# A change to a kernel

A Trainium2 kernel in Tile for eight cores. Each change is traced through the code before it is run; then its result is given, and at the end why.

## The inputs

From the reference program:

~~~python
D_MODEL = 1024
BATCH = 1
SEQ = 2048
DEPTH = 1
D_RNN = D_MODEL
RNN_BLOCKS = 16
RNN_BLOCK = D_RNN // RNN_BLOCKS
CONV_WIDTH = 4
LRU_C = 8.0
N_HEADS = 8
HEAD_DIM = D_MODEL // (2 * N_HEADS)
V_DIM = 2 * HEAD_DIM
D_QK = N_HEADS * 2 * HEAD_DIM
D_ATTN = N_HEADS * V_DIM
Q_BLOCK = 128
SPLIT_SIZES = (D_RNN, D_RNN, D_QK, D_QK, D_ATTN, D_ATTN, 2 * D_MODEL)
D_IN_TOTAL = sum(SPLIT_SIZES)
NORM_EPS = 1e-6
kernel_name = "hawk_diffattn_gated_parallel_block"
_first_inputs = setup_float32
_narrow_inputs = setup_float32
~~~

The reference program's inputs, by name, type and shape, before any split over the cores:

~~~text
x: bfloat16 [1, 2048, 1024]
pre_g: bfloat16 [1, 1024]
post_g: bfloat16 [1, 1024]
w_in: bfloat16 [1, 1024, 8192]
conv_w: bfloat16 [1, 4, 1024]
conv_b: bfloat16 [1, 1024]
lru_wa: bfloat16 [1, 16, 64, 64]
lru_ba: bfloat16 [1, 16, 64]
lru_wx: bfloat16 [1, 16, 64, 64]
lru_bx: bfloat16 [1, 16, 64]
lru_a: bfloat16 [1, 1024]
attn_lq1: bfloat16 [1, 64]
attn_lk1: bfloat16 [1, 64]
attn_lq2: bfloat16 [1, 64]
attn_lk2: bfloat16 [1, 64]
subln_g: bfloat16 [1, 128]
w_br_rnn: bfloat16 [1, 1024, 1024]
w_br_attn: bfloat16 [1, 1024, 1024]
w_out: bfloat16 [1, 1024, 1024]
~~~

## The kernel

This version passes the check below.

~~~python
import concourse.bass as bass
import concourse.tile as tile
from concourse import mybir
from concourse.kernels.custom_comms.mesh import tile_mesh_alltoall_device
from concourse.replica_groups import get_cc_xor_peer_info
ALL = ("core_a", "core_b", "hbm")
F32 = mybir.dt.float32
BF = mybir.dt.bfloat16
ACT = mybir.ActivationFunctionType
ALU = mybir.AluOpType
AX = mybir.AxisListType
GROUPS = [list(range(8))]
EPS = 1e-6
LAM_INIT = 0.2
BOUND = 64.0
THR = (BOUND * 8.0) ** 2
def input_shard_spec():
    return {
        "conv_w": (None, None, ALL),
        "conv_b": (None, ALL),
        "lru_wa": (None, ALL, None, None),
        "lru_wx": (None, ALL, None, None),
        "lru_ba": (None, ALL, None),
        "lru_bx": (None, ALL, None),
        "lru_a": (None, ALL),
    }
def kernel(tc, ins, outs):
    nc = tc.nc
    out = outs[0]
    pid = nc.sync.partition_id()
    V, S, G, T = nc.vector, nc.scalar, nc.gpsimd, nc.tensor
    from contextlib import ExitStack
    with ExitStack() as st:
        cst = st.enter_context(tc.tile_pool(name="cst", bufs=1))
        big = st.enter_context(tc.tile_pool(name="big", bufs=1))
        ov = st.enter_context(tc.tile_pool(name="ov", bufs=1))
        wk = st.enter_context(tc.tile_pool(name="wk", bufs=2))
        sm = st.enter_context(tc.tile_pool(name="sm", bufs=4))
        pp = st.enter_context(tc.tile_pool(name="pp", bufs=2, space=bass.MemoryType.PSUM))
        ps_s = st.enter_context(tc.tile_pool(name="pss", bufs=4, space=bass.MemoryType.PSUM))
        ps_o = st.enter_context(tc.tile_pool(name="pso", bufs=2, space=bass.MemoryType.PSUM))
        ET = mybir.EngineType
        man = ExitStack()
        man.enter_context(tc.manual_schedule(engines={ET.PE, ET.SP, ET.Pool}))
        PIECES = ((0, 0, 2), (0, 2, 4), (0, 4, 8), (1, 0, 4), (1, 4, 8))
        ugs = [ov.tile([128, 8, t1 - t0, 128], BF, name=f"ug{p}{t0}", offset=p * 16384 + t0 * 2048) for p, t0, t1 in PIECES]
        def ug(p, t):
            for (pp_, t0, t1), tile_ in zip(PIECES, ugs):
                if pp_ == p and t0 <= t < t1:
                    return tile_[:, :, t - t0, :]
        wgm = ov.tile([128, 8, 2048], BF, name="wgm", offset=32768)
        wA = ov.tile([128, 8, 6, 128], BF, name="wA", offset=81920)
        xo = big.tile([128, 2, 1024], BF, name="xo")
        for p in range(2):
            nc.sync.dma_start(out=xo[:, p, :], in_=ins["x"][0, bass.ds(pid * 128 + p * 1024, 128), :])
        wv = ins["w_in"].rearrange("o (t p) f -> p (o t) f", p=128)
        def load_wA(part):
            return nc.sync.dma_start(out=wA[:, :, part, :], in_=wv[:, :, bass.ds(pid * 128 + part * 1024, 128)])
        def load_wgm(c):
            c0, c1 = c
            return nc.sync.dma_start(out=wgm[:, :, c0:c1], in_=wv[:, :, 6144 + c0:6144 + c1])
        load_wgm((0, 256))
        load_wA(2)
        load_wA(3)
        wg = cst.tile([128, 2, 128], BF, name="wg")
        V.memset(wg[0:64, :, 64:128], 0.0)
        V.memset(wg[64:128, :, 0:64], 0.0)
        for i, n in enumerate(("lru_wa", "lru_wx")):
            for g in range(2):
                nc.sync.dma_start(out=wg[g * 64:(g + 1) * 64, i, g * 64:(g + 1) * 64], in_=ins[n][0, g])
        lam_in = cst.tile([128, 4, 64], BF, name="lam_in")
        for i, n in enumerate(("attn_lq1", "attn_lk1", "attn_lq2", "attn_lk2")):
            nc.sync.dma_start(out=lam_in[:, i, :], in_=ins[n][0, :].partition_broadcast(128))
        prg = cst.tile([8, 128], BF, name="prg")
        S.dma_start(out=prg[:], in_=ins["pre_g"][0].rearrange("(t p) -> t p", p=128))
        prm = cst.tile([17, 128], BF, name="prm")
        S.dma_start(out=prm[0:4, :], in_=ins["conv_w"][0])
        S.dma_start(out=prm[4:5, :], in_=ins["conv_b"][:, :])
        S.dma_start(out=prm[5:6, :], in_=ins["lru_ba"][0].rearrange("g j -> (g j)").unsqueeze(0))
        ident = cst.tile([128, 128], BF, name="ident")
        G.memset(ident[:], 1.0)
        G.affine_select(out=ident[:], in_=ident[:], pattern=[[-1, 128]], compare_op=ALU.is_equal, fill=0.0, base=0, channel_multiplier=1)
        mhalf = cst.tile([128, 8], F32, name="mhalf")
        G.memset(mhalf[:], -0.5)
        for r0, src in ((6, ins["lru_bx"][0].rearrange("g j -> (g j)").unsqueeze(0)), (7, ins["lru_a"][:, :]),
                        (8, ins["subln_g"][:, :]), (9, ins["post_g"][0].rearrange("(t p) -> t p", p=128))):
            G.dma_start(out=prm[r0:r0 + src.shape[0], :], in_=src)
        def rsqrt(dst, src, n):
            G.tensor_tensor(dst, src, mhalf[:, 0:n], ALU.pow)
        qz = big.tile([128, 2, 2048], BF, name="qz")
        kz = big.tile([128, 2, 2048], BF, name="kz")
        lo, hi = slice(0, 64), slice(64, 128)
        V.memset(kz[hi, 0, :], 0.0)
        V.memset(kz[lo, 1, :], 0.0)
        uo = big.tile([128, 2, 8, 128], BF, name="uo")
        gcol = cst.tile([128, 8], F32, name="gcol")
        ppr = pp.tile([128, 8], BF, tag="p", name="ppr")
        T.transpose(ppr[:], prg[:], ident[0:8, 0:8])
        V.tensor_copy(gcol[:], ppr[:])
        uns = []
        for p in range(2):
            ss = sm.tile([128, 2], F32, tag="ss", name="ss")
            sq = wk.tile([128, 512], BF, tag="xc", name="sq", bufs=1)
            S.activation(sq[:], xo[:, p, 0:512], ACT.Square, accum_out=ss[:, 0:1])
            sq2 = wk.tile([128, 512], BF, tag="th", name="sq2", bufs=1)
            V.scalar_tensor_tensor(sq2[:], xo[:, p, 512:1024], 1.0, xo[:, p, 512:1024], ALU.mult, ALU.mult, accum_out=ss[:, 1:2])
            ms = sm.tile([128, 1], F32, tag="ms", name="ms")
            V.tensor_scalar(ms[:], ss[:, 0:1], ss[:, 1:2], 1024.0 * EPS, ALU.add, ALU.add)
            rs = sm.tile([128, 1], F32, tag="rs", name="rs")
            rsqrt(rs[:], ms[:], 1)
            un = wk.tile([128, 1024], BF, tag="un", name="un")
            for h in range(2):
                V.tensor_scalar(un[:, h * 512:(h + 1) * 512], xo[:, p, h * 512:(h + 1) * 512], rs[:], 32.0, ALU.mult, ALU.mult)
            uns.append(un)
        with tc.collective(replica_groups=GROUPS, shared_outs=[t_[:] for t_ in ugs], sems=len(PIECES), stream="u") as cc:
            incs = []
            for k, (p, t0, t1) in enumerate(PIECES):
                pt = ps_s.tile([128, t1 - t0, 128], BF, tag="s", name="pt")
                for t in range(t0, t1):
                    T.transpose(pt[:, t - t0, :], uns[p][:, t * 128:(t + 1) * 128], ident[:])
                V.tensor_tensor(uo[:, p, t0:t1, :], pt[:], gcol[:, t0:t1].unsqueeze(2).to_broadcast([128, t1 - t0, 128]), ALU.mult)
                incs.append(cc.remote_dma_broadcast_einops(
                    ugs[k][:].rearrange("p r t k -> p r (t k)"), uo[:, p, t0:t1, :].rearrange("p t k -> p (t k)"),
                    remote_sem=cc.sems[k], repeat="R p f -> S p R f"))
            trig = cc.last_trigger.ins.name
            for k in range(len(PIECES)):
                cc.wait_inc(cc.sems[k], incs[k], acquire=[ugs[k][:]])
        late = []
        for f, arg in ((load_wA, 4), (load_wA, 5), (load_wA, 0), (load_wA, 1), (load_wgm, (256, 1024)), (load_wgm, (1024, 2048))):
            ld = f(arg)
            if not late:
                tc.add_manual_dep(ld.ins, trig, mybir.DependencyInfo(mybir.DependencyClass.Sync, mybir.DependencyReason.DATA), reason="loads after the sends")
            late.append(ld)
        xq = cst.tile([64, 2, 1024], BF, name="xq")
        uq = big.tile([128, 8, 2, 64], BF, name="uq")
        for q in range(2):
            nc.sync.dma_start(out=xq[:, q, :], in_=ins["x"][0, bass.ds(pid * 64 + 1024 + q * 512, 64), :])
            for h in range(2):
                nc.sync.dma_start(out=uq[:, h * 4:h * 4 + 4, q, :], in_=ugs[3 + h][:, bass.ds(pid // 2 + q * 4, 1), :, bass.ds(pid % 2 * 64, 64)].squeeze(1))
        post_b = cst.tile([128, 1024], BF, name="post_b")
        nc.sync.dma_start(out=post_b[:], in_=ins["post_g"][0, :].partition_broadcast(128))
        G.memset(qz[hi, 0, :], 0.0)
        G.memset(qz[lo, 1, :], 0.0)
        bones = cst.tile([128, 2], BF, name="bones")
        G.memset(bones[:], 0.0)
        G.memset(bones[0:64, 0:1], 1.0)
        G.memset(bones[64:128, 1:2], 1.0)
        onec = cst.tile([128, 1], BF, name="onec")
        G.memset(onec[:], 1.0)
        xr = big.tile([128, 3 + 2048], BF, name="xr")
        G.memset(xr[:, 0:3], 0.0)
        va = big.tile([128, 16, 129], BF, name="va")
        G.memset(va[:, :, 128:129], 1.0)
        for r in (64, 96):
            G.memset(kz[r:r + 1, 0, :], 1.0)
            G.memset(kz[r - 64:r - 63, 1, :], 1.0)
        prmf = cst.tile([128, 17], F32, name="prmf")
        ppr = pp.tile([128, 17], BF, tag="p", name="ppr")
        T.transpose(ppr[:], prm[:], ident[0:17, 0:17])
        V.tensor_copy(prmf[:], ppr[:])
        hb = cst.tile([128, 2], F32, name="hb")
        V.tensor_scalar(hb[:], prmf[:, 5:7], 0.5, None, ALU.mult)
        cwf = prmf[:, 0:4]
        ab = cst.tile([128, 4], F32, name="ab")
        S.activation(ab[:, 0:1], prmf[:, 7:8], ACT.Abs)
        S.activation(ab[:, 0:1], ab[:, 0:1], ACT.Exp, scale=-1.0)
        S.activation(ab[:, 0:1], ab[:, 0:1], ACT.Ln, bias=1.0)
        V.tensor_scalar(ab[:, 1:2], prmf[:, 7:8], -1.0, 0.0, ALU.mult, ALU.max)
        V.tensor_tensor(ab[:, 2:3], ab[:, 0:1], ab[:, 1:2], ALU.add)
        sp4 = cst.tile([128, 2], F32, name="sp4")
        V.tensor_scalar(sp4[:, 0:1], ab[:, 2:3], 4.0, None, ALU.mult)
        V.tensor_scalar(sp4[:, 1:2], ab[:, 2:3], -4.0, None, ALU.mult)
        subf = cst.tile([128, 1], F32, name="subf")
        V.tensor_scalar(subf[:], prmf[:, 8:9], (1.0 - LAM_INIT) * 0.5, None, ALU.mult)
        pg32 = cst.tile([128, 8], F32, name="pg32")
        V.tensor_scalar(pg32[:], prmf[:, 9:17], 32.0, None, ALU.mult)
        gt = big.tile([128, 2, 8, 256], BF, name="gt")
        W = {"later": lambda k, fn: fn()}
        def gm_unit(u):
            ps = pp.tile([128, 2, 256], F32, tag="p", name="ps")
            for j in range(2):
                col = (u * 2 + j) * 128
                for t in range(8):
                    T.matmul(ps[:, j, 0:128], wgm[:, t, col:col + 128], uo[:, 0, t, :], start=t == 0, stop=t == 7)
                for t in range(8):
                    T.matmul(ps[:, j, 128:256], wgm[:, t, col:col + 128], uq[:, t, :, :], start=t == 0, stop=t == 7)
                if j == 0:
                    yield
            tg = wk.tile([128, 2, 256], BF, tag="tg", name="tg", bufs=1)
            S.activation(tg[:], ps[:], ACT.Tanh, scale=0.5)
            d = (u % 4) * 2
            def evac():
                V.tensor_scalar(gt[:, u // 4, d:d + 2, :], tg[:], 0.5, 0.5, ALU.mult, ALU.add)
            W["later"](1, evac)
            yield
        def gm_half(u, p):
            ps = pp.tile([128, 2, 128], F32, tag="p", name="ps")
            for j in range(2):
                col = (u * 2 + j) * 128
                for t in range(8):
                    rhs = uo[:, 0, t, :] if p == 0 else uq[:, t, :, :]
                    T.matmul(ps[:, j, :], wgm[:, t, col:col + 128], rhs, start=t == 0, stop=t == 7)
            tg = wk.tile([128, 2, 128], BF, tag="tg", name="tg", bufs=1)
            S.activation(tg[:], ps[:], ACT.Tanh, scale=0.5)
            d = (u % 4) * 2
            def evac():
                V.tensor_scalar(gt[:, u // 4, d:d + 2, p * 128:p * 128 + 128], tg[:], 0.5, 0.5, ALU.mult, ALU.add)
            W["later"](1, evac)
        gm_half(0, 0)
        def mm(ps, part, c, ts):
            for t in ts:
                T.matmul(ps, wA[:, t, part, :], ug(c // 2, t)[:, (c % 2) * 4:(c % 2) * 4 + 4, :], start=t == 0, stop=t == 7)
        def qk_mm(tiles, p, t0, t1):
            for g in range(4):
                mm(tiles[g][:], 2 + g % 2, p * 2 + g // 2, range(t0, t1))
        def qk_evac(tiles, p):
            res = []
            for g in range(4):
                c, n = p * 2 + g // 2, g % 2
                tk = slice(c * 512, (c + 1) * 512)
                ps = tiles[g]
                sqn = wk.tile([128, 512], BF, tag="sqn", name="sqn", bufs=4)
                if n == 0:
                    V.tensor_copy(qz[lo, 0, tk], ps[lo, :])
                    V.tensor_copy(qz[hi, 1, tk], ps[hi, :])
                    V.tensor_tensor(sqn[lo, :], qz[lo, 0, tk], qz[lo, 0, tk], ALU.mult)
                    V.tensor_tensor(sqn[hi, :], qz[hi, 1, tk], qz[hi, 1, tk], ALU.mult)
                else:
                    S.copy(kz[lo, 0, tk], ps[lo, :])
                    S.copy(kz[hi, 1, tk], ps[hi, :])
                    S.activation(sqn[:], ps[:], ACT.Square)
                res.append((n, c, sqn))
            return res
        pnq = ps_o.tile([128, 16, 2, 2], F32, tag="o", name="pnq")
        def qk_norm(res):
            for n, c, sqn in res:
                for k in range(4):
                    T.matmul(pnq[:, c * 4 + k, n, :], sqn[:, k * 128:(k + 1) * 128], bones[:], start=True, stop=True)
        t0 = [ps_s.tile([128, 512], F32, tag="s", name="pqk") for _ in range(4)]
        qk_mm(t0, 0, 0, 2)
        qk_mm(t0, 0, 2, 4)
        qk_mm(t0, 0, 4, 8)
        r0 = qk_evac(t0, 0)
        t1 = [ps_s.tile([128, 512], F32, tag="s", name="pqk") for _ in range(4)]
        qk_mm(t1, 1, 0, 4)
        qk_norm(r0)
        qk_mm(t1, 1, 4, 8)
        r1 = qk_evac(t1, 1)
        sza = big.tile([128, 16, 128], BF, name="sza")
        def vza(u):
            ps = pp.tile([128, 2, 256], F32, tag="p", name="ps")
            for j in range(2):
                ti = u * 2 + j
                for t in range(8):
                    T.matmul(ps[:, j, :], ug(ti // 8, t)[:, ti % 8, :], wA[:, t, 4:6, :], start=t == 0, stop=t == 7)
            ti = u * 2
            tz = wk.tile([128, 2, 128], F32, tag="tz", name="tz")
            S.activation(tz[:], ps[:, :, 128:256], ACT.Tanh, scale=0.5)
            V.tensor_copy(va[:, ti:ti + 2, 0:128], ps[:, :, 0:128])
            V.scalar_tensor_tensor(sza[:, ti:ti + 2, :], tz[:], 1.0, ps[:, :, 128:256], ALU.add, ALU.mult)
        yrs = big.tile([128, 8, 2, 128], BF, name="yrs")
        a = ov.tile([128, 2048], F32, name="a", offset=65536)
        m2 = ov.tile([128, 2048], F32, name="m2", offset=73728)
        bb = ov.tile([128, 2048], F32, name="bb", offset=94208)
        lam_t = cst.tile([128, 64], F32, name="lam_t")
        lam_s = cst.tile([128, 4], F32, name="lam_s")
        for i in range(2):
            V.scalar_tensor_tensor(lam_t[:], lam_in[:, 2 * i, :], 1.0, lam_in[:, 2 * i + 1, :], ALU.mult, ALU.mult, accum_out=lam_s[:, i:i + 1])
        S.activation(lam_s[:, 0:2], lam_s[:, 0:2], ACT.Exp)
        V.tensor_tensor(lam_s[:, 2:3], lam_s[:, 0:1], lam_s[:, 1:2], ALU.subtract)
        lam = cst.tile([128, 1], F32, name="lam")
        V.tensor_scalar(lam[:], lam_s[:, 2:3], LAM_INIT, None, ALU.add)
        def xr_proj(c):
            ps = ps_s.tile([128, 512], F32, tag="s", name="ps")
            mm(ps[:], 0, c, range(8))
            S.copy(xr[:, 3 + c * 512:3 + (c + 1) * 512], ps[:])
            xc = wk.tile([128, 512], F32, tag="xc", name="xc", bufs=1)
            S.activation(xc[:], xr[:, c * 512:c * 512 + 512], ACT.Identity, bias=prmf[:, 4:5], scale=cwf[:, 0:1])
            for k in range(1, 3):
                V.scalar_tensor_tensor(xc[:], xr[:, c * 512 + k:c * 512 + k + 512], cwf[:, k:k + 1], xc[:], ALU.mult, ALU.add)
            xb = W[f"xb{c}"] = wk.tile([128, 512], BF, tag="xb", name="xb", bufs=3)
            V.scalar_tensor_tensor(xb[:], xr[:, c * 512 + 3:c * 512 + 515], cwf[:, 3:4], xc[:], ALU.mult, ALU.add)
        def lru(c):
            xb = W[f"xb{c}"]
            tk = slice(c * 512, (c + 1) * 512)
            pr = ps_s.tile([128, 512], F32, tag="s", name="pr")
            T.matmul(pr[:], wg[:, 0, :], xb[:], start=True, stop=True)
            tr = wk.tile([128, 512], F32, tag="tr", name="tr")
            S.activation(tr[:], pr[:], ACT.Tanh, bias=hb[:, 0:1], scale=0.5)
            pi = ps_s.tile([128, 512], F32, tag="s", name="pi")
            T.matmul(pi[:], wg[:, 1, :], xb[:], start=True, stop=True)
            ti_ = wk.tile([128, 512], BF, tag="ti", name="ti_")
            S.activation(ti_[:], pi[:], ACT.Tanh, bias=hb[:, 1:2], scale=0.5)
            S.activation(a[:, tk], tr[:], ACT.Exp, bias=sp4[:, 1:2], scale=sp4[:, 1:2])
            th = wk.tile([128, 512], F32, tag="th", name="th", bufs=1)
            S.activation(th[:], tr[:], ACT.Tanh, bias=sp4[:, 0:1], scale=sp4[:, 0:1])
            (V if c == 3 else G).tensor_tensor(tr[:], a[:, tk], a[:, tk], ALU.mult)
            V.scalar_tensor_tensor(m2[:, tk], tr[:], 1.0, th[:], ALU.add, ALU.mult)
            V.scalar_tensor_tensor(bb[:, tk], ti_[:], 1.0, xb[:], ALU.add, ALU.mult)
        for step in ("x0", "v0", "x1", "v1", "x2", "n", "l0", "v2", "x3", "v3", "l1", "o", "g1", "l2", "v4", "w", "l3", "v5", "v6", "g2", "v7"):
            if step[0] == "v":
                vza(int(step[1]))
            elif step[0] == "x":
                xr_proj(int(step[1]))
            elif step[0] == "l":
                lru(int(step[1]))
            elif step[0] == "g":
                for _ in gm_unit(int(step[1])):
                    pass
            elif step == "n":
                qk_norm(r1)
                nm1 = cst.tile([128, 4], BF, name="nm1")
                V.tensor_reduce(nm1[:].rearrange("p (n c) -> p n c", n=2), pnq[:].rearrange("p t n c -> p n c t"), AX.X, ALU.max)
            elif step == "o":
                pk = ps_o.tile([2, 2, 128], BF, tag="o", name="pk")
                for n in range(2):
                    T.transpose(pk[:, n, :], nm1[:, n * 2:n * 2 + 2], ident[:])
                nm2 = cst.tile([2, 4], F32, name="nm2")
                V.tensor_reduce(nm2[:, 0:2], pk[:], AX.X, ALU.max)
                V.tensor_tensor(nm2[:, 2:3], nm2[:, 0:1], nm2[:, 1:2], ALU.mult)
                okb = cst.tile([2, 1], BF, name="okb")
                V.tensor_scalar(okb[:], nm2[:, 2:3], THR, None, ALU.is_le)
            else:
                pk2 = ps_o.tile([1, 1], F32, tag="o", name="pk2")
                T.matmul(pk2[:], okb[:], bones[0:2, 0:1], start=True, stop=True)
                oki = cst.tile([1, 1], mybir.dt.int32, name="oki")
                V.tensor_copy(oki[:], pk2[:])
        S.activation(m2[:], m2[:], ACT.Sqrt)
        man.close()
        nok = nc.values_load(oki[0:1, 0:1], min_val=0, max_val=2)
        with tc.If(nok < 2, preferred_fallthrough_block=False):
            nmz = big.tile([128, 2, 128], BF, name="nmz")
            V.memset(nmz[:], 0.0)
            for i in range(16):
                qs = slice(i * 128, (i + 1) * 128)
                nk = (i + 1) * 128
                nch = (nk + 511) // 512
                mx = sm.tile([128, 2, 4], F32, tag="mx", name="mx")
                for c in range(2):
                    for ch in range(nch):
                        w = min(512, nk - ch * 512)
                        ps = pp.tile([128, 512], F32, tag="p", name="ps")
                        last = ch == nch - 1
                        T.matmul(ps[:, 0:w], qz[:, c, qs], kz[:, c, ch * 512:ch * 512 + w], start=True, stop=True)
                        if last:
                            dm = wk.tile([128, 128], F32, tag="dm", name="dm", bufs=1)
                            V.tensor_copy(dm[:], ps[:, w - 128:w])
                            G.affine_select(out=dm[:], in_=dm[:], pattern=[[-1, 128]], compare_op=ALU.is_ge, fill=-3e38, base=0, channel_multiplier=1)
                            V.reduce_max(mx[:, c, ch:ch + 1], dm[:], axis=AX.X)
                            if w > 128:
                                m1 = sm.tile([128, 1], F32, tag="m1", name="m1")
                                V.reduce_max(m1[:], ps[:, 0:w - 128], axis=AX.X)
                                V.tensor_tensor(mx[:, c, ch:ch + 1], mx[:, c, ch:ch + 1], m1[:], ALU.max)
                        else:
                            V.reduce_max(mx[:, c, ch:ch + 1], ps[:], axis=AX.X)
                nf = sm.tile([128, 2], F32, tag="nf", name="nf")
                V.tensor_reduce(nf[:], mx[:, :, 0:nch], AX.X, ALU.max, negate=True)
                for c in range(2):
                    r = 64 - 64 * c
                    V.tensor_copy(nmz[:, c, r:r + 1], nf[:, c:c + 1])
                    V.tensor_tensor(nmz[:, c, r + 32:r + 33], nf[:, c:c + 1], nmz[:, c, r:r + 1], ALU.subtract)
                    pm = ps_o.tile([128, 128], BF, tag="o", name="pm")
                    T.transpose(pm[:], nmz[:, c, :], ident[:])
                    for rr in (r, r + 32):
                        V.tensor_copy(qz[rr:rr + 1, c, qs], pm[rr:rr + 1, :])
        man2 = ExitStack()
        man2.enter_context(tc.manual_schedule(engines={ET.PE, ET.SP, ET.DVE}))
        pending = []
        def later(k, fn):
            if W.get("now"):
                fn()
            else:
                pending.append([k, fn])
        def tick():
            due = [p for p in pending if p[0] <= 1]
            pending[:] = [[k - 1, fn] for k, fn in pending if k > 1]
            for _, fn in due:
                fn()
        W["later"] = later
        def prod(c):
            tk = slice(c * 512, (c + 1) * 512)
            bm = G.tensor_tensor(bb[:, tk], bb[:, tk], m2[:, tk], ALU.mult)
            tc.add_manual_dep(bm.ins, W["mask"], mybir.DependencyInfo(mybir.DependencyClass.NoSync, mybir.DependencyReason.DATA), reason="behind the masks")
        def scan(c):
            tk = slice(c * 512, (c + 1) * 512)
            h = m2
            V.tensor_tensor_scan(h[:, tk], a[:, tk], bb[:, tk], 0.0 if c == 0 else h[:, c * 512 - 1:c * 512], ALU.mult, ALU.add)
        def exchange():
            W["yrv"] = ov.tile([128, 8, 2, 128], BF, name="yrv", offset=90112)
            tile_mesh_alltoall_device(
                tc, W["yrv"][:].rearrange("p r a k -> p r (a k)"), yrs[:].rearrange("p r a k -> p r (a k)"), replica_groups=GROUPS, stream="r")
            for n, o, src in (("wbr", 0, "w_br_rnn"), ("wba", 16384, "w_br_attn"), ("wo", 65536, "w_out")):
                W[n] = ov.tile([128, 8, 1024], BF, name=n, offset=o)
                nc.sync.dma_start(out=W[n][:], in_=ins[src].rearrange("o (t p) f -> p (o t) f", p=128))
        def zr_proj(c):
            tk = slice(c * 512, (c + 1) * 512)
            ps = pp.tile([128, 512], F32, tag="p", name="ps")
            mm(ps[:], 1, c, range(4))
            yield
            mm(ps[:], 1, c, range(4, 8))
            tz2 = wk.tile([128, 512], F32, tag="tz2", name="tz2", bufs=1)
            S.activation(tz2[:], ps[:], ACT.Tanh, scale=0.5)
            def evac():
                V.scalar_tensor_tensor(tz2[:], tz2[:], 1.0, ps[:], ALU.add, ALU.mult)
                ydst = yrs[:, c * 4:c * 4 + 4, 0, :] if c < 2 else yrs[:, :, 1, (c - 2) * 64:(c - 2) * 64 + 64]
                ns = 4 if c < 2 else 8
                V.scalar_tensor_tensor(
                    ydst, m2[:, tk].rearrange("p (s k) -> p s k", s=ns), 0.25,
                    tz2[:].rearrange("p (s k) -> p s k", s=ns), ALU.mult, ALU.mult)
                if c == 3:
                    exchange()
            later(1, evac)
            yield
        gmi = [None]
        def gms():
            for u in range(3, 8):
                yield from gm_unit(u)
        def rnn():
            g = gmi[0] = gms()
            gm_half(0, 1)
            yield
            for k in range(6):
                if k >= 2:
                    prod(k - 2)
                next(g)
                yield
            for c in range(4):
                scan(c)
                yield from zr_proj(c)
        def br_r(p, pl=pp, tg_="p"):
            if p == 0:
                W["trg"] = ov.tile([128, 8, 256], BF, name="trg", offset=81920)
            pk_ = slice(p * 128, (p + 1) * 128)
            for d4 in range(2):
                ps = pl.tile([128, 4, 128], F32, tag=tg_, name="ps")
                for j in range(4):
                    dt = d4 * 4 + j
                    for e in range(8):
                        T.matmul(ps[:, j, :], W["wbr"][:, e, dt * 128:(dt + 1) * 128], W["yrv"][:, e, p, :], start=e == 0, stop=e == 7)
                    if j == 1:
                        yield
                V.tensor_tensor(W["trg"][:, d4 * 4:d4 * 4 + 4, pk_], ps[:], gt[:, 0, d4 * 4:d4 * 4 + 4, pk_], ALU.mult)
                yield
        yas = [big.tile([128, 8, w], BF, name=f"yas{p}") for p, w in enumerate((128, 64, 64))]
        yav = [big.tile([128, 8, w], BF, name=f"yav{p}") for p, w in enumerate((128, 64, 64))]
        def send(p, ot, og, r0, nr):
            with tc.collective(replica_groups=GROUPS, shared_outs=[og[:]], sems=2, stream=f"o{p}") as cc:
                for arm in tc.SwitchCoreId([ET.Pool], n=256):
                    me = arm.logical % 8
                    to = get_cc_xor_peer_info(arm.logical, me, node_id_4=arm.node_id_4)
                    for n in range(2):
                        cs = slice(n * 512, (n + 1) * 512)
                        cc.remote_dma(og[:, me, cs], ot[:, cs], remote_sem=cc.sems[n], pid=to.peer_pid,
                                      routing_id=to.peer_routing_id, dma_engine_mask=to.peer_dma_mask)
                    if me == 0:
                        inc = sum(
                            bin(get_cc_xor_peer_info(arm.logical ^ r, r, node_id_4=arm.node_id_4).peer_dma_mask).count("1")
                            for r in range(8))
                        for n in range(2):
                            cc.wait_inc(cc.sems[n], inc, acquire=[og[:, :, n * 512:(n + 1) * 512]])
            with tc.If(pid == 0, preferred_fallthrough_block=True):
                for n in range(2):
                    cs = slice(n * 512, (n + 1) * 512)
                    nc.sync.dma_start(
                        out=out[0, r0:r0 + nr, cs].rearrange("(r k) f -> k r f", r=8), in_=og[:, :, cs]
                    )
        def tail0(p=0):
            pk_ = slice(p * 128, (p + 1) * 128)
            mT = ov.tile([128, 8, 128], BF, name=f"mT{p}", offset=86016 + p * 2048)
            for d4 in range(2):
                ps = pp.tile([128, 4, 128], F32, tag="p", name="ps")
                for j in range(4):
                    dt = d4 * 4 + j
                    for e in range(8):
                        T.matmul(ps[:, j, :], W["wba"][:, e, dt * 128:(dt + 1) * 128], yav[p][:, e, :], start=e == 0, stop=e == 7)
                    if j == 1:
                        yield
                tm = wk.tile([128, 4, 128], F32, tag="tz2", name="tm", bufs=1)
                V.tensor_tensor(tm[:], ps[:], gt[:, 1, d4 * 4:d4 * 4 + 4, pk_], ALU.mult)
                V.tensor_tensor(mT[:, d4 * 4:d4 * 4 + 4, :], tm[:], W["trg"][:, d4 * 4:d4 * 4 + 4, pk_], ALU.add)
                yield
            yy = ov.tile([128, 2, 512], F32, name="yy", offset=94208)
            s2 = sm.tile([128, 4], F32, tag="s2", name="s2")
            ysq = wk.tile([128, 512], BF, tag="xc", name="ysq", bufs=1)
            yf = yy[:].rearrange("p n f -> p (n f)")
            for n, (c0, w) in enumerate(((0, 512), (512, 512))):
                cs = slice(c0, c0 + w)
                ps = pp.tile([128, 512], F32, tag="p", name="ps")
                for dt in range(8):
                    T.matmul(ps[:, 0:w], mT[:, dt, :], W["wo"][:, dt, cs], start=dt == 0, stop=dt == 7)
                    if dt == 3:
                        yield
                S.activation(ysq[:, 0:w], ps[:, 0:w], ACT.Square, accum_out=s2[:, n:n + 1])
                def evac(cs=cs, ps=ps, w=w):
                    V.scalar_tensor_tensor(yf[:, cs], ps[:, 0:w], 32.0, post_b[:, cs], ALU.mult, ALU.mult)
                later(1, evac)
                yield
            ms = sm.tile([128, 1], F32, tag="ms", name="ms")
            V.tensor_scalar(ms[:], s2[:, 1:2], s2[:, 0:1], 1024.0 * EPS, ALU.add, ALU.add)
            rs = sm.tile([128, 1], F32, tag="rs", name="rs")
            rsqrt(rs[:], ms[:], 1)
            ot = wk.tile([128, 1024], BF, tag="un", name="ot")
            def fin():
                for n in range(2):
                    cs = slice(n * 512, (n + 1) * 512)
                    V.scalar_tensor_tensor(ot[:, cs], yy[:, n, :], rs[:], xo[:, p, cs], ALU.mult, ALU.add)
            later(2, fin)
            def out_():
                og = ov.tile([128, 8, 1024], BF, name="og0", offset=32768)
                send(0, ot, og, 0, 1024)
            later(4, out_)
            yield
        def tailT(p):
            k0 = 64 + p * 64
            pk_ = slice(k0, k0 + 64)
            mT = ov.tile([128, 8, 64], BF, name=f"mT{p}", offset=87040 + p * 1024)
            for d4 in range(2):
                ps = ps_s.tile([128, 4, 64], F32, tag="s", name="ps")
                for j in range(4):
                    dt = d4 * 4 + j
                    for e in range(8):
                        T.matmul(ps[:, j, :], W["wba"][:, e, dt * 128:(dt + 1) * 128], yav[p][:, e, :], start=e == 0, stop=e == 7)
                tm = wk.tile([128, 4, 64], F32, tag="tz2", name="tm", bufs=1)
                V.tensor_tensor(tm[:], ps[:], gt[:, 1, d4 * 4:d4 * 4 + 4, pk_], ALU.mult)
                V.tensor_tensor(mT[:, d4 * 4:d4 * 4 + 4, :], tm[:], W["trg"][:, d4 * 4:d4 * 4 + 4, pk_], ALU.add)
                yield
            banks = [ps_s.tile([128, 4, 64], F32, tag="s", name="ps") for _ in range(2)]
            for dh in range(2):
                for eh in range(2):
                    for j in range(4):
                        e0 = (eh * 4 + j) * 128
                        for dt in range(dh * 4, dh * 4 + 4):
                            T.matmul(banks[eh][:, j, :], W["wo"][:, dt, e0:e0 + 128], mT[:, dt, :],
                                     start=dt == 0 and j == 0, stop=dt == 7, skip_group_check=True)
                if dh == 0:
                    yield
            yts, sqs = [], []
            for eh in range(2):
                ps = banks[eh]
                sqT = wk.tile([128, 4, 64], BF, tag="sqT", name="sqT")
                S.activation(sqT[:], ps[:], ACT.Square)
                yT = wk.tile([128, 4, 64], BF, tag="yT", name="yT")
                V.tensor_tensor(yT[:], ps[:], pg32[:, eh * 4:eh * 4 + 4].unsqueeze(2).to_broadcast([128, 4, 64]), ALU.mult)
                yts.append(yT)
                sqs.append(sqT)
            yield
            py = pp.tile([64, 1024], BF, tag="p", name="py")
            pq = pp.tile([64, 1], F32, tag="p", name="pq")
            for eh in range(2):
                for j in range(4):
                    T.matmul(pq[:], sqs[eh][:, j, :], onec[:], start=eh == 0 and j == 0, stop=eh == 1 and j == 3)
                for j in range(4):
                    e0 = (eh * 4 + j) * 128
                    T.transpose(py[:, e0:e0 + 128], yts[eh][:, j, :], ident[:])
            ms = sm.tile([64, 1], F32, tag="ms", name="ms")
            V.tensor_scalar(ms[:], pq[:], 1.0, 1024.0 * EPS, ALU.mult, ALU.add)
            rs = sm.tile([64, 1], F32, tag="rs", name="rs")
            G.tensor_tensor(rs[:], ms[:], mhalf[0:64, 0:1], ALU.pow)
            yield
            ot = wk.tile([64, 1024], BF, tag="un", name="ot")
            xres = xq[:, p - 1, :]
            for n in range(2):
                cs = slice(n * 512, (n + 1) * 512)
                V.scalar_tensor_tensor(ot[:, cs], py[:, cs], rs[:], xres[:, cs], ALU.mult, ALU.add)
            og = ov.tile([64, 8, 1024], BF, name=f"og{p}", offset=49152 if p == 1 else 0)
            send(p, ot, og, 512 + p * 512, 512)
            yield
        batches = [(i, j0, min(2, i + 1 - j0)) for i in range(16) for j0 in range(0, i + 1, 2)]
        pts, pos = {}, {}
        def emit_S(b):
            i, j0, n = batches[b]
            qs = slice(i * 128, (i + 1) * 128)
            ps = ps_s.tile([128, 2, 2, 128], F32, tag="s", name="ps")
            for jj in range(n):
                j = j0 + jj
                for c in range(2):
                    T.matmul(ps[:, jj, c, :], kz[:, c, j * 128:(j + 1) * 128], qz[:, c, qs], start=True, stop=True)
            pt = wk.tile([128, 2, 2, 128], BF, tag="pt", name="pt", bufs=6)
            S.activation(pt[:, 0:n], ps[:, 0:n], ACT.Exp, scale=0.125)
            if j0 + n == i + 1:
                af = G.affine_select(out=pt[:, n - 1], in_=pt[:, n - 1], pattern=[[0, 2], [1, 128]], compare_op=ALU.is_ge, fill=0.0, base=0, channel_multiplier=-1)
                W["mask"] = af.ins.name
            pts[b] = pt
        def emit_AV(b):
            i, j0, n = batches[b]
            if j0 == 0:
                pos[i] = ps_o.tile([128, 2, 256], F32, tag="o", name="po")
            po, pt = pos[i], pts.pop(b)
            for jj in range(n):
                j = j0 + jj
                for c in range(2):
                    T.matmul(po[:, c, 0:129], pt[:, jj, c, :], va[:, j, :], start=j == 0 and c == 0, stop=j == i, skip_group_check=True)
            if j0 + n < i + 1:
                return None
            ri = sm.tile([128, 2], F32, tag="ri", name="ri")
            V.reciprocal(ri[:], po[:, :, 128])
            l2 = sm.tile([128, 1], F32, tag="l2", name="l2")
            V.tensor_tensor(l2[:], ri[:, 1:2], lam[:], ALU.mult)
            t2 = wk.tile([128, 128], F32, tag="t2", name="t2")
            V.tensor_scalar(t2[:], po[:, 1, 0:128], l2[:], None, ALU.mult)
            o = wk.tile([128, 128], F32, tag="o", name="o", bufs=4)
            V.scalar_tensor_tensor(o[:], po[:, 0, 0:128], ri[:, 0:1], t2[:], ALU.mult, ALU.subtract)
            ss = sm.tile([128, 1], F32, tag="ss", name="ss")
            V.scalar_tensor_tensor(t2[:], o[:], 1.0, o[:], ALU.mult, ALU.mult, accum_out=ss[:])
            ms = sm.tile([128, 1], F32, tag="ms", name="ms")
            V.tensor_scalar(ms[:], ss[:], 1.0 / 128, EPS, ALU.mult, ALU.add)
            rs = sm.tile([128, 1], F32, tag="rs", name="rs")
            rsqrt(rs[:], ms[:], 1)
            ya = wk.tile([128, 128], BF, tag="ya", name="ya", bufs=4)
            def gate():
                V.scalar_tensor_tensor(ya[:], o[:], rs[:], sza[:, i, :], ALU.mult, ALU.mult)
            later(2, gate)
            return ya
        def emit_T(i, ya):
            pm = pp.tile([128, 128], BF, tag="p", name="pm")
            T.transpose(pm[:], ya[:], ident[:])
            if i < 8:
                V.tensor_scalar(yas[0][:, i, :], pm[:], subf[:], None, ALU.mult)
            else:
                r2 = (i % 4) * 2
                V.tensor_scalar(yas[i // 4 - 1][:, r2:r2 + 2, :], pm[:].rearrange("p (s k) -> p s k", s=2), subf[:], None, ALU.mult)
            if i in (7, 11, 15):
                q = {7: 0, 11: 1, 15: 2}[i]
                tile_mesh_alltoall_device(tc, yav[q][:], yas[q][:], replica_groups=GROUPS, stream=f"a{q}")
        def chain():
            yield from rnn()
            yield from gmi[0]
            yield from br_r(0)
            yield from tail0()
        fill = chain()
        pend = []
        AHEAD = 3
        nb = len(batches)
        cost = [n + 1 + (2 if i < 4 else 0) for i, _, n in batches]
        used, done, total = 0, 0, 32
        span = sum(cost[:-4])
        for b in range(AHEAD):
            emit_S(b)
        for b in range(nb):
            if b + AHEAD < nb:
                emit_S(b + AHEAD)
            used += cost[b]
            while done < min(total, total * used // span):
                next(fill, None)
                done += 1
            ya = emit_AV(b)
            tick()
            pend = [(d - 1, i, y) for d, i, y in pend]
            while pend and pend[0][0] <= 0:
                emit_T(*pend.pop(0)[1:])
            if ya is not None:
                pend.append((5, batches[b][0], ya))
        for _ in fill:
            pass
        r1_, t1_, t2_ = br_r(1, ps_s, "s"), tailT(1), tailT(2)
        next(r1_)
        tick()
        next(r1_)
        tick()
        next(r1_)
        tick()
        for _, i, y in pend:
            emit_T(i, y)
        for g in (r1_, t1_, t1_, t1_, t2_, t1_, t2_, t1_, t2_, t1_, t2_, t2_, t2_):
            next(g)
            tick()
        man2.close()
~~~

## The check

Each version is built for the chip and then run in the instruction-level simulator with its race detector on. The run must end, and the outputs must be finite and agree with the reference within bounds. A version can fail by a data race, a semaphore race, a deadlock, NaN or inf, wrong values, a read of memory that it has not written, or a refusal by the build. The simulator fills memory that was never written with NaN and refuses most reads of bytes that still belong to an earlier tile. Tile gives a tile its slot at its first write; tiles of one tag take their slots in the order in which the code first writes them, while other ready work may be reordered; a deadlock over slots is found when the kernel is built.

## Change 1, to the kernel above

~~~diff
--- before.py
+++ after.py
@@ -87,11 +87,9 @@
             G.dma_start(out=prm[r0:r0 + src.shape[0], :], in_=src)
         def rsqrt(dst, src, n):
             G.tensor_tensor(dst, src, mhalf[:, 0:n], ALU.pow)
-        qz = big.tile([128, 2, 2048], BF, name="qz")
-        kz = big.tile([128, 2, 2048], BF, name="kz")
+        qz = big.tile([128, 2048], BF, name="qz")
+        kz = big.tile([128, 2048], BF, name="kz")
         lo, hi = slice(0, 64), slice(64, 128)
-        V.memset(kz[hi, 0, :], 0.0)
-        V.memset(kz[lo, 1, :], 0.0)
         uo = big.tile([128, 2, 8, 128], BF, name="uo")
         gcol = cst.tile([128, 8], F32, name="gcol")
         ppr = pp.tile([128, 8], BF, tag="p", name="ppr")
@@ -139,8 +137,8 @@
                 nc.sync.dma_start(out=uq[:, h * 4:h * 4 + 4, q, :], in_=ugs[3 + h][:, bass.ds(pid // 2 + q * 4, 1), :, bass.ds(pid % 2 * 64, 64)].squeeze(1))
         post_b = cst.tile([128, 1024], BF, name="post_b")
         nc.sync.dma_start(out=post_b[:], in_=ins["post_g"][0, :].partition_broadcast(128))
-        G.memset(qz[hi, 0, :], 0.0)
-        G.memset(qz[lo, 1, :], 0.0)
+        osl = big.tile([128, 16, 128], BF, name="osl")
+        G.memset(osl[:], 0.0)
         bones = cst.tile([128, 2], BF, name="bones")
         G.memset(bones[:], 0.0)
         G.memset(bones[0:64, 0:1], 1.0)
@@ -151,9 +149,6 @@
         G.memset(xr[:, 0:3], 0.0)
         va = big.tile([128, 16, 129], BF, name="va")
         G.memset(va[:, :, 128:129], 1.0)
-        for r in (64, 96):
-            G.memset(kz[r:r + 1, 0, :], 1.0)
-            G.memset(kz[r - 64:r - 63, 1, :], 1.0)
         prmf = cst.tile([128, 17], F32, name="prmf")
         ppr = pp.tile([128, 17], BF, tag="p", name="ppr")
         T.transpose(ppr[:], prm[:], ident[0:17, 0:17])
@@ -221,13 +216,10 @@
                 ps = tiles[g]
                 sqn = wk.tile([128, 512], BF, tag="sqn", name="sqn", bufs=4)
                 if n == 0:
-                    V.tensor_copy(qz[lo, 0, tk], ps[lo, :])
-                    V.tensor_copy(qz[hi, 1, tk], ps[hi, :])
-                    V.tensor_tensor(sqn[lo, :], qz[lo, 0, tk], qz[lo, 0, tk], ALU.mult)
-                    V.tensor_tensor(sqn[hi, :], qz[hi, 1, tk], qz[hi, 1, tk], ALU.mult)
+                    V.tensor_copy(qz[:, tk], ps[:])
+                    V.tensor_tensor(sqn[:], qz[:, tk], qz[:, tk], ALU.mult)
                 else:
-                    S.copy(kz[lo, 0, tk], ps[lo, :])
-                    S.copy(kz[hi, 1, tk], ps[hi, :])
+                    S.copy(kz[:, tk], ps[:])
                     S.activation(sqn[:], ps[:], ACT.Square)
                 res.append((n, c, sqn))
             return res
@@ -329,40 +321,54 @@
         man.close()
         nok = nc.values_load(oki[0:1, 0:1], min_val=0, max_val=2)
         with tc.If(nok < 2, preferred_fallthrough_block=False):
-            nmz = big.tile([128, 2, 128], BF, name="nmz")
-            V.memset(nmz[:], 0.0)
             for i in range(16):
                 qs = slice(i * 128, (i + 1) * 128)
                 nk = (i + 1) * 128
                 nch = (nk + 511) // 512
-                mx = sm.tile([128, 2, 4], F32, tag="mx", name="mx")
-                for c in range(2):
+                po = ps_o.tile([128, 2, 256], F32, tag="o", name="po")
+                for c, rows in enumerate((lo, hi)):
+                    mx = sm.tile([128, 4], F32, tag="mx", name="mx")
+                    pss = []
                     for ch in range(nch):
                         w = min(512, nk - ch * 512)
-                        ps = pp.tile([128, 512], F32, tag="p", name="ps")
-                        last = ch == nch - 1
-                        T.matmul(ps[:, 0:w], qz[:, c, qs], kz[:, c, ch * 512:ch * 512 + w], start=True, stop=True)
-                        if last:
+                        ps = ps_s.tile([128, 512], F32, tag="s", name="ps")
+                        pss.append((ps, w))
+                        T.matmul(ps[:, 0:w], qz[rows, qs], kz[rows, ch * 512:ch * 512 + w], start=True, stop=True)
+                        if ch == nch - 1:
                             dm = wk.tile([128, 128], F32, tag="dm", name="dm", bufs=1)
                             V.tensor_copy(dm[:], ps[:, w - 128:w])
                             G.affine_select(out=dm[:], in_=dm[:], pattern=[[-1, 128]], compare_op=ALU.is_ge, fill=-3e38, base=0, channel_multiplier=1)
-                            V.reduce_max(mx[:, c, ch:ch + 1], dm[:], axis=AX.X)
+                            V.reduce_max(mx[:, ch:ch + 1], dm[:], axis=AX.X)
                             if w > 128:
                                 m1 = sm.tile([128, 1], F32, tag="m1", name="m1")
                                 V.reduce_max(m1[:], ps[:, 0:w - 128], axis=AX.X)
-                                V.tensor_tensor(mx[:, c, ch:ch + 1], mx[:, c, ch:ch + 1], m1[:], ALU.max)
+                                V.tensor_tensor(mx[:, ch:ch + 1], mx[:, ch:ch + 1], m1[:], ALU.max)
                         else:
-                            V.reduce_max(mx[:, c, ch:ch + 1], ps[:], axis=AX.X)
-                nf = sm.tile([128, 2], F32, tag="nf", name="nf")
-                V.tensor_reduce(nf[:], mx[:, :, 0:nch], AX.X, ALU.max, negate=True)
-                for c in range(2):
-                    r = 64 - 64 * c
-                    V.tensor_copy(nmz[:, c, r:r + 1], nf[:, c:c + 1])
-                    V.tensor_tensor(nmz[:, c, r + 32:r + 33], nf[:, c:c + 1], nmz[:, c, r:r + 1], ALU.subtract)
-                    pm = ps_o.tile([128, 128], BF, tag="o", name="pm")
-                    T.transpose(pm[:], nmz[:, c, :], ident[:])
-                    for rr in (r, r + 32):
-                        V.tensor_copy(qz[rr:rr + 1, c, qs], pm[rr:rr + 1, :])
+                            V.reduce_max(mx[:, ch:ch + 1], ps[:], axis=AX.X)
+                    nf = sm.tile([128, 1], F32, tag="nf", name="nf")
+                    V.tensor_reduce(nf[:], mx[:, 0:nch], AX.X, ALU.max, negate=True)
+                    V.tensor_scalar(nf[:], nf[:], 0.125, None, ALU.mult)
+                    for ch, (ps, w) in enumerate(pss):
+                        ex = wk.tile([128, 512], BF, tag="un", name="ex")
+                        S.activation(ex[:, 0:w], ps[:, 0:w], ACT.Exp, bias=nf[:], scale=0.125)
+                        if ch == nch - 1:
+                            G.affine_select(out=ex[:, w - 128:w], in_=ex[:, w - 128:w], pattern=[[-1, 128]], compare_op=ALU.is_ge, fill=0.0, base=0, channel_multiplier=1)
+                        for k in range(w // 128):
+                            j = ch * 4 + k
+                            pm = pp.tile([128, 128], BF, tag="p", name="pm")
+                            T.transpose(pm[:], ex[:, k * 128:(k + 1) * 128], ident[:])
+                            pj = wk.tile([128, 128], BF, tag="ya", name="pj", bufs=4)
+                            V.tensor_copy(pj[:], pm[:])
+                            T.matmul(po[:, c, 0:129], pj[:], va[:, j, :], start=j == 0 and c == 0, stop=j == i, skip_group_check=True)
+                ri = sm.tile([128, 2], F32, tag="ri", name="ri")
+                V.reciprocal(ri[:], po[:, :, 128])
+                l2 = sm.tile([128, 1], F32, tag="l2", name="l2")
+                V.tensor_tensor(l2[:], ri[:, 1:2], lam[:], ALU.mult)
+                t2 = wk.tile([128, 128], F32, tag="t2", name="t2")
+                V.tensor_scalar(t2[:], po[:, 1, 0:128], l2[:], None, ALU.mult)
+                V.scalar_tensor_tensor(osl[:, i, :], po[:, 0, 0:128], ri[:, 0:1], t2[:], ALU.mult, ALU.subtract)
+            V.memset(qz[:], 0.0)
+            V.memset(va[:, :, 0:128], 0.0)
         man2 = ExitStack()
         man2.enter_context(tc.manual_schedule(engines={ET.PE, ET.SP, ET.DVE}))
         pending = []
@@ -377,13 +383,10 @@
             for _, fn in due:
                 fn()
         W["later"] = later
-        def prod(c):
-            tk = slice(c * 512, (c + 1) * 512)
-            bm = G.tensor_tensor(bb[:, tk], bb[:, tk], m2[:, tk], ALU.mult)
-            tc.add_manual_dep(bm.ins, W["mask"], mybir.DependencyInfo(mybir.DependencyClass.NoSync, mybir.DependencyReason.DATA), reason="behind the masks")
         def scan(c):
             tk = slice(c * 512, (c + 1) * 512)
             h = m2
+            V.tensor_tensor(bb[:, tk], bb[:, tk], m2[:, tk], ALU.mult)
             V.tensor_tensor_scan(h[:, tk], a[:, tk], bb[:, tk], 0.0 if c == 0 else h[:, c * 512 - 1:c * 512], ALU.mult, ALU.add)
         def exchange():
             W["yrv"] = ov.tile([128, 8, 2, 128], BF, name="yrv", offset=90112)
@@ -419,19 +422,19 @@
             g = gmi[0] = gms()
             gm_half(0, 1)
             yield
-            for k in range(6):
-                if k >= 2:
-                    prod(k - 2)
-                next(g)
-                yield
             for c in range(4):
+                if c < 3:
+                    for _ in range(2):
+                        next(g)
+                        yield
                 scan(c)
                 yield from zr_proj(c)
-        def br_r(p, pl=pp, tg_="p"):
+        def br_r(p, pls=((pp, "p"), (pp, "p"))):
             if p == 0:
                 W["trg"] = ov.tile([128, 8, 256], BF, name="trg", offset=81920)
             pk_ = slice(p * 128, (p + 1) * 128)
             for d4 in range(2):
+                pl, tg_ = pls[d4]
                 ps = pl.tile([128, 4, 128], F32, tag=tg_, name="ps")
                 for j in range(4):
                     dt = d4 * 4 + j
@@ -565,20 +568,21 @@
             og = ov.tile([64, 8, 1024], BF, name=f"og{p}", offset=49152 if p == 1 else 0)
             send(p, ot, og, 512 + p * 512, 512)
             yield
-        batches = [(i, j0, min(2, i + 1 - j0)) for i in range(16) for j0 in range(0, i + 1, 2)]
+        batches = [(i, j0, min(4, i + 1 - j0)) for i in range(16) for j0 in range(0, i + 1, 4)]
         pts, pos = {}, {}
         def emit_S(b):
             i, j0, n = batches[b]
             qs = slice(i * 128, (i + 1) * 128)
-            ps = ps_s.tile([128, 2, 2, 128], F32, tag="s", name="ps")
+            ps = [ps_s.tile([128, 4, 128], F32, tag="s", name="ps") for _ in range(2)]
             for jj in range(n):
                 j = j0 + jj
-                for c in range(2):
-                    T.matmul(ps[:, jj, c, :], kz[:, c, j * 128:(j + 1) * 128], qz[:, c, qs], start=True, stop=True)
-            pt = wk.tile([128, 2, 2, 128], BF, tag="pt", name="pt", bufs=6)
-            S.activation(pt[:, 0:n], ps[:, 0:n], ACT.Exp, scale=0.125)
+                for c, rows in enumerate((lo, hi)):
+                    T.matmul(ps[c][:, jj, :], kz[rows, j * 128:(j + 1) * 128], qz[rows, qs], start=True, stop=True)
+            pt = wk.tile([128, 2, 4, 128], BF, tag="pt", name="pt", bufs=4)
+            for c in range(2):
+                S.activation(pt[:, c, 0:n], ps[c][:, 0:n], ACT.Exp, scale=0.125)
             if j0 + n == i + 1:
-                af = G.affine_select(out=pt[:, n - 1], in_=pt[:, n - 1], pattern=[[0, 2], [1, 128]], compare_op=ALU.is_ge, fill=0.0, base=0, channel_multiplier=-1)
+                af = G.affine_select(out=pt[:, :, n - 1], in_=pt[:, :, n - 1], pattern=[[0, 2], [1, 128]], compare_op=ALU.is_ge, fill=0.0, base=0, channel_multiplier=-1)
                 W["mask"] = af.ins.name
             pts[b] = pt
         def emit_AV(b):
@@ -589,7 +593,7 @@
             for jj in range(n):
                 j = j0 + jj
                 for c in range(2):
-                    T.matmul(po[:, c, 0:129], pt[:, jj, c, :], va[:, j, :], start=j == 0 and c == 0, stop=j == i, skip_group_check=True)
+                    T.matmul(po[:, c, 0:129], pt[:, c, jj, :], va[:, j, :], start=j == 0 and c == 0, stop=j == i, skip_group_check=True)
             if j0 + n < i + 1:
                 return None
             ri = sm.tile([128, 2], F32, tag="ri", name="ri")
@@ -597,7 +601,7 @@
             l2 = sm.tile([128, 1], F32, tag="l2", name="l2")
             V.tensor_tensor(l2[:], ri[:, 1:2], lam[:], ALU.mult)
             t2 = wk.tile([128, 128], F32, tag="t2", name="t2")
-            V.tensor_scalar(t2[:], po[:, 1, 0:128], l2[:], None, ALU.mult)
+            V.scalar_tensor_tensor(t2[:], po[:, 1, 0:128], l2[:], osl[:, i, :], ALU.mult, ALU.subtract)
             o = wk.tile([128, 128], F32, tag="o", name="o", bufs=4)
             V.scalar_tensor_tensor(o[:], po[:, 0, 0:128], ri[:, 0:1], t2[:], ALU.mult, ALU.subtract)
             ss = sm.tile([128, 1], F32, tag="ss", name="ss")
@@ -627,13 +631,15 @@
             yield from gmi[0]
             yield from br_r(0)
             yield from tail0()
+            yield from r1_
+        r1_ = br_r(1, ((pp, "p"), (ps_s, "s")))
         fill = chain()
         pend = []
-        AHEAD = 3
+        AHEAD = 2
         nb = len(batches)
-        cost = [n + 1 + (2 if i < 4 else 0) for i, _, n in batches]
-        used, done, total = 0, 0, 32
-        span = sum(cost[:-4])
+        cost = [n + 2 + (2 if i < 4 else 0) for i, _, n in batches]
+        used, done, total = 0, 0, 34
+        span = sum(cost[:-2])
         for b in range(AHEAD):
             emit_S(b)
         for b in range(nb):
@@ -649,19 +655,14 @@
             while pend and pend[0][0] <= 0:
                 emit_T(*pend.pop(0)[1:])
             if ya is not None:
-                pend.append((5, batches[b][0], ya))
-        for _ in fill:
-            pass
-        r1_, t1_, t2_ = br_r(1, ps_s, "s"), tailT(1), tailT(2)
-        next(r1_)
-        tick()
-        next(r1_)
-        tick()
-        next(r1_)
-        tick()
+                pend.append((3, batches[b][0], ya))
+        t1_, t2_ = tailT(1), tailT(2)
+        for g in (r1_, r1_, t1_):
+            next(g)
+            tick()
         for _, i, y in pend:
             emit_T(i, y)
-        for g in (r1_, t1_, t1_, t1_, t2_, t1_, t2_, t1_, t2_, t1_, t2_, t2_, t2_):
+        for g in (t1_, t1_, t1_, t1_, t1_, t2_, t2_, t2_, t2_, t2_, t2_):
             next(g)
             tick()
         man2.close()
~~~

### Trace

1. Hunks in order.
   - `qz`, `kz` become `[128, 2048]`, and the zero and one-row memsets go.
   - `osl` (`big`, bf16) is added and zeroed on Pool.
   - `qk_evac` writes all 128 partitions at once.
   - The `tc.If(nok < 2)` body becomes a full softmax attention writing `osl`, using tags `s`, `p`, `o`, `un`, `ya`, `dm`; it then zeroes `qz` and `va[:, :, 0:128]`.
   - `prod` goes; its multiply moves to VectorE inside `scan`, and `rnn` is reordered.
   - `br_r` takes a pool per `d4`; `r1_` joins `chain`.
   - Batches hold up to 4 key blocks, with two PSUM tiles each; `pt` is `[128, 2, 4, 128]`, bufs 4.
   - `emit_AV` adds `osl`; AHEAD, cost, total, the `pend` delay and the tail order change.

2. Space. `qz` and `kz` lose 8192 bytes per partition, `nmz` loses 512, `osl` adds 4096, and `pt` goes from 6×1024 to 4×2048, adding 2048. The total shrinks. `ex` (1024 bytes) fits the 2048-byte `un` slot and `pj` equals `ya`. Each `[128, 4, 128]` fp32 tile is one 2 KiB bank; pools of 2+4+2 fill the eight banks as before.

3. Are the unpadded operands fully written and legal? `V.tensor_copy(qz[:, tk], ps[:])` and `S.copy(kz[:, tk], ps[:])` run for c = 0..3 and cover columns 0..2047 on every partition. Score matmuls take `kz[rows, ...]` and `qz[rows, ...]`, both starting at partition 0 or 64, so K=64 row tiles agree with the operands. The norm matmul with `bones` still sums each half of `sqn` separately.

4. Do two row tiles meet in one PSUM bank? The Trainium skill (PSUM page) warns that two TensorE writes from different row tiles of one tiling mode into one bank × quadrant collide when nothing orders them. Here `ps = [ps_s.tile(...) for _ in range(2)]` and `ps[c][:, jj, :]` give c=0 and c=1 separate tiles, hence separate banks. On reuse, batch b+2 takes banks freed only after the exponential of batch b read them, so the older row tile's writes have landed. In the fallback branch each `ps` is also written by one `rows` only.

5. Slots with AHEAD=2. S(0) and S(1) take all four `s` slots. At b=0, S(2) waits for exp(0), which needs only matmuls issued earlier on PE. At b=20, S(22) waits on exp(20) the same way. At b=38 and 39 no S is emitted. Live `pt` tiles are b, b+1, b+2: three of four.

6. Is `pt` read where unwritten? For row 0, n=1: `pt[:, c, 0:1]` is written for both c, the mask covers `pt[:, :, 0]`, and AV reads `pt[:, c, 0, :]`. For row 5, second batch, j0=4, n=2: blocks 0 and 1 are written, the mask lands on block 1 (j=5), and AV reads both. Pattern `[[0, 2], [1, 128]]` matches shape [128, 2, 128], query minus key. Nothing beyond n is read.

7. Accumulation in `po`. `start=j == 0 and c == 0` clears the bank once; the first c=1 matmul finds its columns' bits clear and overwrites. PE order is manual, so c=0 comes first. In the fallback PE is scheduled automatically; c=1's first product waits for a later `pj`, whose tag order follows c=0's, so the earlier matmul is ready first, although no printed line fixes that order.

8. Arithmetic with `osl`. `t2 = po1*l2 - osl`, then `o = po0*ri0 - t2 = po0*ri0 - po1*l2 + osl`. With the branch untaken, `G.memset(osl[:], 0.0)` leaves the old formula. With it taken, zero `qz` gives scores 0 and weights 1; zeroed `va` gives zero numerators while column 128 still counts keys, so `ri` is finite and `o = osl`. The VectorE operands are one PSUM and one SBUF tensor.

9. Fallback slots. `pss` holds at most nch=4 tiles, exactly the four `s` slots, and the c=1 tiles wait for c=0's exponentials, which depend only on already written tiles. `ex` has two slots, each freed by its transposes. `po` holds one `o` slot. No cycle appears. Pool touches only `dm` and `ex`, both in SBUF. Masked entries are selected away rather than multiplied.

10. `scan`. Does the multiply see square-rooted `m2`? `S.activation(m2[:], m2[:], ACT.Sqrt)` precedes, and Tile tracks the dependency. Multiply, then scan into the same `m2` columns, in DVE order; for c=1 the initial value is column 511, written by scan 0. The semaphore between dependent VectorE instructions is Tile's. The removed manual edge served only the removed Pool multiply.

11. Yield count. `rnn`: 1 + 6 + 8 = 15. The remaining `gms`: 10 − 6 = 4. `br_r(0)`: 4. `tail0`: 4+4+1 = 9. Sum 32, then `r1_` has 4. There are 40 batches; costs sum to 26+42+66+90 = 224, span 212. `used` reaches 212 at b=37, so 34 calls are made and `r1_` stands at its second yield. The post-loop `r1_, r1_` reach yields 3 and 4 without StopIteration. `tailT` has 6 yields; `t1_` gets 1+5 and `t2_` gets 6.

12. Several steps in one batch? used is 5, 11, 18, 26: calls 0, 1, 2, 4. At b=3 the second half of unit 3 and the first half of `zr_proj(0)` come together; two `p` tiles suffice, because the gate tile is released after its tanh. Afterwards cost ≤ 6 gives at most one call per batch. A `zr_proj` or `r1_` tile held across a yield leaves one `p` slot for `pm`.

13. Is `ya` written before its transpose? The gate queued with `later(2)` runs in the tick of b+1; `pend` at 3 emits at b+3. For row 15 (b=39) the first post-loop tick runs the gate, before the `emit_T` loop. Live `ya` tiles never pass four.

14. Exchanges. Row 7 ends at b=11 and a0 is sent at b=14; `exchange` follows call 15 at b=16; row 11 ends at b=23 and a1 goes at b=26. `tail0` ends at b=35, `fin` at tick 36, `out_` at tick 38, after `ot`. Core 0's wait for o0 needs the peers' a0 and r data, sent earlier by every core. `t1_` reads `yav[1]` before `emit_T(15)`, but a1 does not depend on row 15.

15. Overlaid `ov` regions. `og2` at 0 covers `wbr`, last read by `r1_`, which ends before `t2_`. `trg`, `yrv` and `wo` still follow the last `zr_proj`. Tile orders the overlaps.

16. Weighing. No fault was followed to a failure. The riskiest new access is the pair of concurrent K=64 row tiles, closed by the separate tiles in `ps = [ps_s.tile(...) for _ in range(2)]`. Residual doubt lies in the fallback's automatic schedule and in how the builder treats slots inside the branch. The forecast is a pass.

Verdict before the run: it passes the check (chance of passing: 82 in 100).

### Result

The version passed the check.

## Why change 1 passed

A near version read memory that it had not written, or went out of bounds:

~~~text
concourse.bass_interp.WorkerFailure: Worker process crashed during simulation: 1 (exit code 1), 2 (exit code 1), 3 (exit code 1), 6 (exit code 1), 7 (exit code 1), 8 (exit code 1)
Worker 1 raised RuntimeError: Attempt to read data for sbuf tensor trg_4063 (id: 755) accessed memory that's potentially conflicting with
- wA_128 (line 52, id: 12)
(The other workers' errors are in this exception's `raised`, and on stderr.)
~~~

From that version to this one:

~~~diff
--- before.py
+++ after.py
@@ -658,13 +658,10 @@
                 pend.append((3, batches[b][0], ya))
         t1_, t2_ = tailT(1), tailT(2)
-        next(r1_)
-        tick()
-        next(t1_)
-        tick()
-        next(t1_)
-        tick()
+        for g in (r1_, r1_, t1_):
+            next(g)
+            tick()
         for _, i, y in pend:
             emit_T(i, y)
-        for g in (r1_, t1_, t1_, t1_, t1_, t2_, t2_, t2_, t2_, t2_, t2_):
+        for g in (t1_, t1_, t1_, t1_, t1_, t2_, t2_, t2_, t2_, t2_, t2_):
             next(g)
             tick()
~~~

The easiest place to break is the order of `br_r(1)` and `tailT(1)` after the batch loop. `br_r` writes `trg` in two halves: `W["trg"][:, d4 * 4:d4 * 4 + 4, pk_]` runs just before yields 2 and 4. `tailT` reads one half before each of its first two yields.

The 40 batches make 34 `next(fill)` calls. The chain before `r1_` has 32 yields, so `r1_` stands at yield 2: dims 0–3 of columns 128–255 are written, dims 4–7 are not.

Here `for g in (r1_, r1_, t1_)` carries `r1_` through yield 4 before `t1_` starts, so both halves exist before they are read.

The near version issued one `next(r1_)`, reaching yield 3, then `t1_` twice. The second `t1_` read `trg[:, 4:8, 128:192]`, which the later `r1_` would have written. `trg` lies at 81920–86015, inside `wA` (81920–94207), so those bytes were still the projection weights'. The message names exactly `trg_4063` against `wA_128`.

The deciding rule is the check's: most reads of bytes still belonging to an earlier tile are refused, this VectorE read of `trg` among them. The order itself comes from the code.

On a chip. No chip run of this version is shown, and a pass in the simulator leaves that open.

The trace in hindsight. The forecast was right. Step 11 decided it: 34 calls, `r1_` at its second yield, then "`r1_, r1_` reach yields 3 and 4". It used this only to exclude StopIteration; no step matched the two `trg` halves with `tailT`'s reads, and step 16 named the row tiles as the riskiest access. Step 7's fallback order ("no printed line fixes that order") was a guess there, but the order holds: all these products write one bank of the one tile `po`, and Tile keeps two TensorE instructions there in queue order. The pass settles the order of the tail in the simulator; whether the test inputs take the fallback branch is not printed, so its races and values stay open, while its slots were settled when the kernel was built.

To carry over. When generators that fill and read one tile by halves are re-interleaved, count which yield each stands at, and check that the half's write precedes the `next` that reads it, above all where the tile overlays an older one.
